# Transformer block: gated linear, forgetting and memory attention, then gated feed-forward

A Trainium2 kernel in Tile, and a series of changes to it. Each change is traced through the code, then its result is given.

The kernel normalises the input, splits operands into high and low `F32R` parts, and forms each product of split operands from three matmuls accumulated in PSUM. In the first half, Python generators are interleaved by `Lanes.run`, which fixes the tensor engine's order under `tc.manual_schedule`; `gate_lane` fills gaps while the memory, gated linear and forgetting attention lanes run. PSUM there is divided into two "pt", two "pm", three "at" and one "o" bank. Vector and scalar instructions evacuate results, GpSimd helps to normalise them, and gates and branch outputs pass through the DRAM tiles `tg_d` and `y_d`. The second half merges the branches, applies the output projection, and runs the feed-forward strips in groups given by `BLOCKS`, adding each group into `acc`; tracked tile reads and writes order these steps.

## The inputs

The reference program's inputs, by name, type and shape:

~~~text
x: float32 [1, 1024, 1024]
mem: float32 [1, 256, 1024]
g_mix: float32 [1, 1024]
w_in: float32 [1, 1024, 6676]
w_gla_a2: float32 [1, 16, 256]
b_gla_a: float32 [1, 256]
g_gla_out: float32 [1, 512]
b_fox_f: float32 [1, 4]
g_fox_q: float32 [1, 128]
g_fox_k: float32 [1, 128]
g_mem: float32 [1, 1024]
w_mem_kv: float32 [1, 1024, 1024]
g_mem_q: float32 [1, 128]
g_mem_k: float32 [1, 128]
b_gate: float32 [1, 3072]
w_branch: float32 [1, 3, 512, 1024]
w_out: float32 [1, 1024, 1024]
g_ffn: float32 [1, 1024]
w_ffn_gate: float32 [1, 1024, 2816]
w_ffn_up: float32 [1, 1024, 2816]
w_ffn_down: float32 [1, 2816, 1024]
~~~

## The kernel

This version passes the check below.

~~~python
from contextlib import ExitStack
import concourse.bass as bass
import concourse.tile as tile
from concourse import mybir
F32 = mybir.dt.float32
F32R = mybir.dt.float32r
AF = mybir.ActivationFunctionType
ALU = mybir.AluOpType
PSUM = bass.MemoryType.PSUM
DRAM = bass.MemoryType.DRAM
P = 128
S = 1024
D = 1024
KT = 8
M = 256
DFF = 2816
NF = DFF // P
EPS = 1e-6
H2 = (slice(0, 512), slice(512, 1024))
BLOCKS = (3, 3, 3, 3, 3, 3, 2, 2)
C_GMIX, C_GMEM, C_GFFN, C_GOUT, C_FQ, C_FK, C_MQ, C_MK, C_BGLA, C_BG, C_BF, NPAR = (
    0, 8, 16, 24, 28, 29, 30, 31, 32, 34, 58, 59)
class Lanes:
    def __init__(self):
        self.t, self.lanes, self.n = 0.0, [], 0
    def add(self, gen, rank, filler=False):
        self.n += 1
        self.lanes.append([(filler, rank, self.n), gen, 0.0, None])
        self.lanes.sort(key=lambda x: x[0])
    def run(self, fillers=False):
        while any(fillers or not x[0][0] for x in self.lanes):
            for x in self.lanes:
                if x[3] is not None and x[3]() is not None:
                    x[2], x[3] = max(x[2], x[3]()), None
            go = [x for x in self.lanes if x[3] is None]
            now = [x for x in go if x[2] <= self.t]
            if not now:
                self.t = min(x[2] for x in go)
                continue
            x = now[0]
            try:
                y = next(x[1])
            except StopIteration:
                self.lanes.remove(x)
                continue
            if callable(y):
                x[3] = y
            else:
                self.t += y[0]
                x[2] = self.t + y[1]
def trunk(tc, xT, memT, wT, wmkv, wmq0, wmq1, wgv, wfox, a2, par, cst, rmask, wbr, wout, wfg, wfu, wfd, outT):
    nc = tc.nc
    root = ExitStack()
    pool = lambda st, name, bufs=1, **kw: st.enter_context(
        tc.tile_pool(name=name, bufs=bufs, reuse_waits="tile", **kw))
    dp = pool(root, "dram", space=DRAM)
    cp = pool(root, "const")
    tg_d = [dp.tile([P, S], F32, name=f"tg_d{j}") for j in range(24)]
    y_d = [dp.tile([P, S], F32, name=f"y_d{j}") for j in range(12)]
    r_d = dp.tile([16, S], F32, name="r_d")
    pr = cp.tile([P, NPAR], F32, name="pr")
    cs = cp.tile([P, 3 * P], F32, name="cs")
    ident = cs[:, 0:P]
    tri = cs[:, P:2 * P]
    ones = cp.tile([P, P], F32, name="ones")
    identr = cp.tile([P, P], F32R, name="identr")
    negr = cp.tile([P, P], F32R, name="negr")
    mhalf = cp.tile([P, 1], F32, name="mhalf")
    hbg = cp.tile([P, 24], F32, name="hbg")
    gs = cp.tile([P, 6], F32, name="gs")
    rc = cp.tile([P, KT], F32, name="rc")
    rbc = cp.tile([P, S], F32, name="rbc")
    def rsqrt_(out, x, n, inv):
        nc.vector.tensor_scalar(out, x, inv, EPS, ALU.mult, ALU.add)
        nc.gpsimd.tensor_tensor(out, out, mhalf.broadcast_to([P, n]), ALU.pow)
    def row_factors(ssqs, pst_col, pst_bc, rcol, rb, tmp):
        for t in range(KT):
            for i, q in enumerate(ssqs):
                nc.tensor.matmul(pst_col[:, t:t + 1], q[:, t * P:(t + 1) * P], ones[:, 0:1], start=i == 0,
                                 stop=i == len(ssqs) - 1)
        rsqrt_(rcol, pst_col[:, :KT], KT, 1.0 / D)
        yield 900, 3200
        for t in range(KT):
            dg = tmp()
            nc.vector.tensor_scalar(dg, ident, rcol[:, t:t + 1], None, ALU.mult)
            nc.tensor.matmul(pst_bc[t // 4][:, (t % 4) * P:(t % 4 + 1) * P], ones, dg, start=True, stop=True)
            yield 214, 0
        for h in range(2):
            nc.scalar.copy(rb[:, H2[h]], pst_bc[h])
    A = ExitStack()
    psA = pool(A, "psA", space=PSUM)
    bank = lambda tag, bufs: psA.tile([P, 512], F32, tag=tag, bufs=bufs, name=tag)
    hp_ = pool(A, "hT")
    hh = [hp_.tile([P, S], F32R, name=f"hh{k}") for k in range(KT)]
    hl = [hp_.tile([P, S], F32R, name=f"hl{k}") for k in range(KT)]
    ts_ = pool(A, "tstage")
    TM = ExitStack()
    tm_ = pool(TM, "tmstage")
    gf = tm_.tile([P, KT, 20], F32, name="gf")
    lanes = Lanes()
    factors = []
    pe = tc.manual_schedule(engines={mybir.EngineType.PE})
    pe.__enter__()
    def t_load(src, cuts=(0, S)):
        raw = ts_.tile([P, S], F32, tag="raw", bufs=2, name="raw")
        hi = ts_.tile([P, S], F32R, tag="whi", bufs=2, name="whi")
        lo = ts_.tile([P, S], F32R, tag="wlo", bufs=2, name="wlo")
        for a, b in zip(cuts, cuts[1:]):
            nc.sync.dma_start(raw[:, a:b], src[:, a:b])
            nc.scalar.copy(hi[:, a:b], raw[:, a:b])
            nc.vector.tensor_tensor(lo[:, a:b], raw[:, a:b], hi[:, a:b].bitcast(F32), ALU.subtract)
        return hi, lo
    def t_mm(ps, hi, lo, k, sl):
        ks = slice(k * P, (k + 1) * P)
        nc.tensor.matmul(ps, hi[:, ks], hh[k][:, sl], start=k == 0, stop=False)
        nc.tensor.matmul(ps, hi[:, ks], hl[k][:, sl], start=False, stop=False)
        nc.tensor.matmul(ps, lo[:, ks], hh[k][:, sl], start=False, stop=k == KT - 1)
    def gate_lane(js):
        for j in js:
            hi, lo = t_load(wT[8 + j])
            z = ts_.tile([P, S], F32, tag="gz", bufs=1, name="gz")
            def evac(sl, ps):
                nc.vector.tensor_tensor(z[:, sl], ps, rbc[:, sl], ALU.mult)
                nc.scalar.activation(z[:, sl], z[:, sl], AF.Tanh, bias=hbg[:, j:j + 1], scale=0.5)
            held = []
            for sl in H2:
                ps = bank("pt", 2)
                for k in range(KT):
                    t_mm(ps, hi, lo, k, sl)
                    yield 640, 0
                held.append((sl, ps))
                if factors or len(held) == 2:
                    yield lambda: factors[0] if factors else None
                    while held:
                        evac(*held.pop(0))
            nc.sync.dma_start(tg_d[j], z)
    def tm_load(src, n):
        raw = tm_.tile([P, 768], F32, tag="raw", bufs=2, name="raw")
        hi = tm_.tile([P, 768], F32R, tag="whi", bufs=5, name="whi")
        lo = tm_.tile([P, 768], F32R, tag="wlo", bufs=5, name="wlo")
        nc.sync.dma_start(raw[:, :n], src)
        nc.scalar.copy(hi[:, :n], raw[:, :n])
        nc.vector.tensor_tensor(lo[:, :n], raw[:, :n], hi[:, :n].bitcast(F32), ALU.subtract)
        return hi, lo
    def strip_lane(src, evac):
        w = [tm_load(src[:, sl], 512) for sl in H2]
        pst = [bank("pm", 2), bank("pm", 2)]
        for k in range(KT):
            hi, lo = (t[:, (k % 4) * P:(k % 4 + 1) * P] for t in w[k // 4])
            for ps, sl in zip(pst, H2):
                nc.tensor.matmul(ps, hi, hh[k][:, sl], start=k == 0, stop=False)
            for ps, sl in zip(pst, H2):
                nc.tensor.matmul(ps, hi, hl[k][:, sl], start=False, stop=False)
            for ps, sl in zip(pst, H2):
                nc.tensor.matmul(ps, lo, hh[k][:, sl], start=False, stop=k == KT - 1)
            yield 1280, 0
        for h, sl in enumerate(H2):
            evac(h, sl, pst[h])
    xh = lambda k, m: hh[k][:, m * P:(m + 1) * P]
    xl = lambda k, m: hl[k][:, m * P:(m + 1) * P]
    def group_lane(src, n, nm, evac, a=xh, b=xl, gate=None):
        w = [tm_load(src[kp], 2 * n) for kp in range(4)]
        for m in range(nm):
            if gate:
                yield lambda m=m: gate(m)
            ps = bank("pm", 2)
            for k in range(KT):
                hi, lo = (t[:, (k % 2) * n:(k % 2 + 1) * n] for t in w[k // 2])
                nc.tensor.matmul(ps[:, :n], a(k, m), hi, start=k == 0, stop=False)
                nc.tensor.matmul(ps[:, :n], a(k, m), lo, start=False, stop=False)
                nc.tensor.matmul(ps[:, :n], b(k, m), hi, start=False, stop=k == KT - 1)
                yield 3 * n / 2.4, 0
            evac(m, ps[:, :n])
    def split_evac(ps, g, hi, lo):
        nc.scalar.activation(hi, ps, AF.Copy, scale=g)
        nc.vector.scalar_tensor_tensor(lo, ps, g, hi.bitcast(F32), ALU.mult, ALU.subtract)
    def head_norm(src, junk, ss):
        nc.scalar.activation(junk, src, AF.Square)
        nc.vector.tensor_reduce(ss, junk.rearrange("p (a b) -> p a b", b=P), mybir.AxisListType.X, ALU.add)
    C = ExitStack()
    cr = pool(C, "cross", side="right")
    kmh = cr.tile([P, 4, M], F32R, name="kmh")
    kml = cr.tile([P, 4, M], F32R, name="kml")
    vmh = cr.tile([P, 2, 512], F32R, name="vmh")
    vml = cr.tile([P, 2, 512], F32R, name="vml")
    st = ExitStack()
    sp = pool(st, "start", side="right")
    nc.gpsimd.memset(ones, 1.0)
    nc.gpsimd.memset(mhalf, -0.5)
    nc.sync.dma_start(pr, par)
    ssq = [sp.tile([P, S], F32, name="ssq"), ts_.tile([P, S], F32, tag="gz", bufs=1, name="ssq_b")]
    ps0 = [[bank("pt", 2), bank("pt", 2)], [bank("pm", 2), bank("pm", 2)]]
    w0 = [t_load(wT[8], (0, 256, S))]
    for k in range(KT):
        xr = sp.tile([P, S], F32, tag="xr", bufs=5, name="xr")
        g = pr[:, C_GMIX + k:C_GMIX + k + 1]
        for sl in H2 if k == 0 else (slice(0, S),):
            nc.sync.dma_start(xr[:, sl], xT[k][:, sl])
            split_evac(xr[:, sl], g, hh[k][:, sl], hl[k][:, sl])
        if k == 0:
            w0.append(t_load(wT[9], (0, 256, S)))
        if k == 1:
            nc.sync.dma_start(cs, cst)
            nc.gpsimd.tensor_copy(identr, ident)
            nc.gpsimd.tensor_copy(negr, cs[:, 2 * P:])
            nc.vector.tensor_scalar(hbg, pr[:, C_BG:C_BG + 24], 0.5, None, ALU.mult)
            nc.vector.tensor_scalar(gs[:, 0:4], pr[:, C_GOUT:C_GOUT + 4], 0.5, None, ALU.mult)
            nc.vector.tensor_scalar(gs[:, 4:5], pr[:, C_FQ:C_FQ + 1], P ** -0.5, None, ALU.mult)
            nc.vector.tensor_scalar(gs[:, 5:6], pr[:, C_MQ:C_MQ + 1], P ** -0.5, None, ALU.mult)
        sq = sp.tile([P, S], F32, tag="sq", bufs=2, name="sq") if k > 1 else ssq[k]
        nc.scalar.activation(sq, xr, AF.Square)
        if k > 1:
            (nc.gpsimd if k % 2 else nc.vector).tensor_tensor(ssq[k % 2], ssq[k % 2], sq, ALU.add)
    for k in range(KT):
        for j in range(2):
            for h, sl in enumerate(H2):
                t_mm(ps0[j][h], *w0[j], k, sl)
    z0 = [sp.tile([P, S], F32, tag="sq", bufs=2, name="z0") for j in range(2)]
    for j in range(2):
        for h, sl in enumerate(H2):
            nc.scalar.copy(z0[j][:, sl], ps0[j][h])
    diag = lambda: cp.tile([P, P], F32, tag="dg", bufs=2, name="dg")
    def start_lane():
        yield 0, 4500
        yield from row_factors(ssq, bank("at", 3), [bank("at", 3), bank("at", 3)], rc, rbc, diag)
        factors.append(lanes.t)
        for j in range(2):
            nc.vector.tensor_tensor(z0[j], z0[j], rbc, ALU.mult)
            nc.scalar.activation(z0[j], z0[j], AF.Tanh, bias=hbg[:, j:j + 1], scale=0.5)
            nc.sync.dma_start(tg_d[j], z0[j])
    mh = sp.tile([P, KT, M], F32R, name="mh")
    ml = sp.tile([P, KT, M], F32R, name="ml")
    rm = cp.tile([P, 2], F32, name="rm")
    mss = sp.tile([P, 2, M], F32, name="mss")
    ma = lambda k, m: mh[:, k, m * P:(m + 1) * P]
    mb = lambda k, m: ml[:, k, m * P:(m + 1) * P]
    def mem_lane():
        for q in range(2):
            mr = sp.tile([P, 4, M], F32, tag="xr", bufs=5, name="mr")
            nc.sync.dma_start(mr, memT[q])
            for kk in range(4):
                k = q * 4 + kk
                split_evac(mr[:, kk, :], pr[:, C_GMEM + k:C_GMEM + k + 1], mh[:, k, :], ml[:, k, :])
            sq = sp.tile([P, 4, M], F32, tag="xr", bufs=5, name="msq")
            nc.scalar.activation(sq, mr, AF.Square)
            nc.vector.tensor_reduce(mss[:, q, :], sq.rearrange("p k m -> p m k"), mybir.AxisListType.X, ALU.add)
        nc.vector.tensor_tensor(mss[:, 0, :], mss[:, 0, :], mss[:, 1, :], ALU.add)
        yield 0, 8000
        ps = bank("at", 3)
        for t in range(2):
            nc.tensor.matmul(ps[:, t:t + 1], mss[:, 0, t * P:(t + 1) * P], ones[:, 0:1], start=True, stop=True)
        rsqrt_(rm, ps[:, :2], 2, 1.0 / D)
        ready = []
        for g in range(2):
            yield lambda g=g: 0 if len(ready) == g else None
            kraw = sp.tile([P, 2, M], F32, tag="kraw", bufs=1, name="kraw")
            kss = cp.tile([P, 4], F32, tag="kss", bufs=1, name="kss")
            def evac(m, ps, kraw=kraw, kss=kss):
                nc.scalar.activation(kraw[:, m, :], ps, AF.Copy, scale=rm[:, m:m + 1])
                junk = cr.tile([P, M], F32, tag="junk", bufs=2, name="junk")
                head_norm(kraw[:, m, :], junk, kss[:, 2 * m:2 * m + 2])
            yield from group_lane(wmkv[2 * g], M, 2, evac, ma, mb)
            def keys(g=g, kraw=kraw, kss=kss):
                rsqrt_(kss, kss, 4, 1.0 / P)
                kv = kraw.rearrange("p m (h c) -> p (m h) c", c=P)
                nc.vector.tensor_tensor(kv, kv, kss.unsqueeze(2).broadcast_to([P, 4, P]), ALU.mult)
                yield 0, 5500
                ps = bank("at", 3)
                for h in range(2):
                    for m in range(2):
                        c = (h * 2 + m) * P
                        nc.tensor.transpose(ps[:, c:c + P], kraw[:, m, h * P:(h + 1) * P], ident)
                fl = lambda t: t[:, 2 * g:2 * g + 2, :].rearrange("p h m -> p (h m)")
                split_evac(ps, pr[:, C_MK:C_MK + 1], fl(kmh), fl(kml))
                ready.append(g)
                yield 430, 0
            lanes.add(keys(), 0)
            def evac(m, ps, g=g):
                sl = slice(g * M, (g + 1) * M)
                split_evac(ps, rm[:, m:m + 1], vmh[:, m, sl], vml[:, m, sl])
            yield from group_lane(wmkv[2 * g + 1], M, 2, evac, ma, mb)
    lanes.add(gate_lane(range(2, 24)), 9, filler=True)
    lanes.add(start_lane(), 0)
    lanes.add(mem_lane(), 1)
    lanes.run()
    assert factors
    st.close()
    CW = ExitStack()
    cw = pool(CW, "crossw", side="right")
    qT = {}
    def mq_evac(grp):
        now = {}
        def evac(m, ps):
            t = m % 4
            if t == 0:
                now["q"] = cw.tile([P, 4, M], F32, tag="qraw", bufs=2, name="qraw")
                now["s"] = cw.tile([P, 8], F32, tag="qss", bufs=2, name="qss")
            q, ss = now["q"], now["s"]
            nc.scalar.activation(q[:, t, :], ps[:, :M], AF.Copy, scale=rc[:, m:m + 1])
            if grp == 0:
                nc.scalar.activation(gf[:, m, :], ps[:, M:M + 20], AF.Copy, scale=rc[:, m:m + 1])
            junk = cr.tile([P, M], F32, tag="junk", bufs=2, name="junk")
            head_norm(q[:, t, :], junk, ss[:, 2 * t:2 * t + 2])
            if t == 3:
                def queries():
                    rsqrt_(ss, ss, 8, 1.0 / P)
                    qv = q.rearrange("p t (h c) -> p (t h) c", c=P)
                    nc.vector.tensor_tensor(qv, qv, ss.unsqueeze(2).broadcast_to([P, 8, P]), ALU.mult)
                    yield 0, 6000
                    for h in range(2):
                        pq = bank("at", 3)
                        for i in range(4):
                            nc.tensor.transpose(pq[:, i * P:(i + 1) * P], q[:, i, h * P:(h + 1) * P], ident)
                        a = cw.tile([P, 512], F32R, tag="qh", bufs=5, name="qh")
                        b = cw.tile([P, 512], F32R, tag="ql", bufs=5, name="ql")
                        split_evac(pq, gs[:, 5:6], a, b)
                        qT[grp * 2 + h, m // 4] = (a, b, lanes.t + 2200)
                        yield 430, 500
                lanes.add(queries(), 0)
        return evac
    crossed = [0]
    def cross_lane(units):
        for h, u in units:
            yield lambda: qT[h, u // 2][2] if (h, u // 2) in qT else None
            qa, qb, _ = qT[h, u // 2]
            ps = bank("at", 3)
            for t in range(2):
                c = ((u % 2) * 2 + t) * P
                o = ps[:, t * M:(t + 1) * M]
                nc.tensor.matmul(o, qa[:, c:c + P], kmh[:, h, :], start=True, stop=False)
                nc.tensor.matmul(o, qa[:, c:c + P], kml[:, h, :], start=False, stop=False)
                nc.tensor.matmul(o, qb[:, c:c + P], kmh[:, h, :], start=False, stop=True)
            mx = cw.tile([P, 2], F32, tag="mx", bufs=3, name="mx")
            sm = cw.tile([P, 2], F32, tag="sm", bufs=3, name="sm")
            pp = cw.tile([P, 2, M], F32, tag="pp", bufs=3, name="pp")
            nc.vector.tensor_reduce(mx, ps.rearrange("p (t m) -> p t m", m=M), mybir.AxisListType.X, ALU.max)
            nc.vector.tensor_scalar(mx, mx, -1.0, None, ALU.mult)
            for t in range(2):
                nc.scalar.activation(pp[:, t, :], ps[:, t * M:(t + 1) * M], AF.Exp, bias=mx[:, t:t + 1],
                                     accum_out=sm[:, t:t + 1])
            nc.vector.reciprocal(sm, sm)
            nc.vector.tensor_tensor(pp, pp, sm.unsqueeze(2).broadcast_to([P, 2, M]), ALU.mult)
            yield 640, 4000
            pt = bank("at", 3)
            for kb in range(2):
                for t in range(2):
                    c = kb * M + t * P
                    nc.tensor.transpose(pt[:, c:c + P], pp[:, t, kb * P:(kb + 1) * P], ident)
            a = cw.tile([P, 512], F32R, tag="pa", bufs=2, name="pa")
            b = cw.tile([P, 512], F32R, tag="pb", bufs=2, name="pb")
            nc.scalar.copy(a, pt)
            nc.vector.tensor_tensor(b, pt, a.bitcast(F32), ALU.subtract)
            yield 430, 2200
            o = bank("o", 1)[:, :M]
            hs = slice(h * P, (h + 1) * P)
            for kb in range(2):
                sl = slice(kb * M, (kb + 1) * M)
                nc.tensor.matmul(o, vmh[:, kb, hs], a[:, sl], start=kb == 0, stop=False)
                nc.tensor.matmul(o, vmh[:, kb, hs], b[:, sl], start=False, stop=False)
                nc.tensor.matmul(o, vml[:, kb, hs], a[:, sl], start=False, stop=kb == 1)
            y = cw.tile([P, M], F32, tag="y", bufs=2, name="y")
            nc.scalar.copy(y, o)
            nc.sync.dma_start(y_d[8 + h][:, u * M:(u + 1) * M], y)
            crossed[0] += 1
            yield 640, 0
    def mq_lane():
        yield from group_lane(wmq0, M + 20, KT, mq_evac(0))
        yield from group_lane(wmq1, M, KT, mq_evac(1), gate=lambda m: 0 if crossed[0] >= (3 if m < 4 else 7) else None)
    units = [(2 * g + h, 2 * hf + u) for g in range(2) for hf in range(2) for h in range(2) for u in range(2)]
    lanes.add(cross_lane(units[0::2]), 0)
    lanes.add(cross_lane(units[1::2]), 0)
    lanes.add(mq_lane(), 2)
    lanes.run()
    CW.close()
    C.close()
    G = ExitStack()
    gp = pool(G, "gla", side="right")
    smask = gp.tile([P, 512], F32, name="smask")
    nc.gpsimd.memset(smask, 1.0)
    nc.gpsimd.memset(smask.rearrange("p (c t) -> p c t", t=64)[:, :, 0:1], 0.0)
    aT = gp.tile([16, S], F32, name="aT")
    a2s = gp.tile([16, M], F32, name="a2s")
    nc.sync.dma_start(a2s, a2)
    at = [gp.tile([P, 512], F32, name=f"at{i}") for i in range(2)]
    for i in range(2):
        nc.gpsimd.memset(at[i], 0.0)
    chunks = lambda t: t.rearrange("p (c t) -> p c t", t=64)
    def gla_lane():
        for h in range(2):
            ps = bank("at", 3)
            for t in range(4):
                nc.tensor.transpose(ps[:16, t * P:(t + 1) * P], gf[:, h * 4 + t, 0:16], ident)
            nc.scalar.copy(aT[:, H2[h]], ps[:16, :])
        yield 860, 1500
        for pair in range(2):
            yield from gla_pair(pair)
    def gla_pair(pair):
        bg = pr[:, C_BGLA + pair:C_BGLA + pair + 1]
        z = gp.tile([P, S], F32, tag="gt", bufs=3, name="z")
        e = gp.tile([P, S], F32, tag="gt", bufs=3, name="e")
        for sl in H2:
            ps = bank("at", 3)
            nc.tensor.matmul(ps, a2s[:, pair * P:(pair + 1) * P], aT[:, sl], start=True, stop=True)
            nc.scalar.activation(e[:, sl], ps, AF.Abs, bias=bg)
            nc.vector.tensor_scalar(z[:, sl], ps, bg, 0.0, ALU.add, ALU.min)
        nc.scalar.activation(e, e, AF.Exp, scale=-1.0)
        nc.scalar.activation(e, e, AF.Ln, bias=1.0)
        nc.vector.tensor_tensor(z, z, e, ALU.subtract)
        cum = gp.tile([P, S], F32, tag="gt", bufs=3, name="cum")
        for sl in H2:
            nc.vector.tensor_tensor_scan(cum[:, sl], smask, z[:, sl], 0.0, ALU.mult, ALU.add)
        last = chunks(cum)[:, :, 63:64]
        dec = gp.tile([P, 16], F32, tag="dec", bufs=2, name="dec")
        nc.scalar.activation(dec, last[:, :, 0], AF.Exp, scale=1.0 / 16)
        yield 1710, 0
        q = gp.tile([P, S], F32, tag="q", name="q")
        kk = gp.tile([P, S], F32, tag="k", name="k")
        ko = gp.tile([P, S], F32, tag="ko", name="ko")
        gv = gp.tile([P, KT, M], F32, tag="gv", name="gv")
        gate = [gp.tile([P, S], F32, tag="gate", bufs=2, name="gate") for h in range(2)]
        def q_evac(h, sl, ps):
            nc.vector.scalar_tensor_tensor(q[:, sl], ps, 0.125, rbc[:, sl], ALU.mult, ALU.mult)
        def k_evac(h, sl, ps):
            nc.vector.tensor_tensor(kk[:, sl], ps, rbc[:, sl], ALU.mult)
        def v_evac(m, ps):
            nc.scalar.activation(gv[:, m, :], ps, AF.Copy, scale=rc[:, m:m + 1])
        yield from strip_lane(wT[pair * 4 + 1], k_evac)
        yield from strip_lane(wT[pair * 4 + 0], q_evac)
        eb = gp.tile([P, S], F32, tag="gt", bufs=3, name="eb")
        nc.vector.tensor_tensor(chunks(eb), last.broadcast_to([P, 16, 64]), chunks(cum), ALU.subtract)
        nc.scalar.activation(eb, eb, AF.Exp, scale=1.0 / 16)
        nc.vector.tensor_tensor(ko, kk, eb, ALU.mult)
        ec = gp.tile([P, S], F32, tag="gt", bufs=3, name="ec")
        nc.scalar.activation(ec, cum, AF.Exp, scale=-1.0 / 16)
        nc.vector.tensor_tensor(kk, kk, ec, ALU.mult)
        ea = gp.tile([P, S], F32, tag="gt", bufs=3, name="ea")
        nc.scalar.activation(ea, cum, AF.Exp, scale=1.0 / 16)
        nc.vector.tensor_tensor(q, q, ea, ALU.mult)
        yield from group_lane(wgv[pair], M, KT, v_evac)
        for h in range(2):
            def g_evac(hf, sl, ps, gt=gate[h]):
                th = gp.tile([P, 512], F32, tag="th", name="th")
                nc.vector.tensor_tensor(gt[:, sl], ps, rbc[:, sl], ALU.mult)
                nc.scalar.activation(th, gt[:, sl], AF.Tanh, scale=0.5)
                nc.vector.scalar_tensor_tensor(gt[:, sl], th, 1.0, gt[:, sl], ALU.add, ALU.mult)
            yield from strip_lane(wT[pair * 4 + 2 + h], g_evac)
        kot = gp.tile([P, KT, P], F32, tag="kot", name="kot")
        for hf in range(2):
            ps = bank("at", 3)
            for t in range(4):
                c = (hf * 4 + t) * P
                nc.tensor.transpose(ps[:, t * P:(t + 1) * P], ko[:, c:c + P], ident)
            nc.scalar.copy(kot[:, hf * 4:hf * 4 + 4, :].rearrange("p t c -> p (t c)"), ps)
            yield 430, 0
        s_c = gp.tile([P, P], F32, tag="state", bufs=10, name="state")
        nc.gpsimd.memset(s_c, 0.0)
        ends = []
        for hf in range(2):
            osb = gp.tile([P, 2, 4, P], F32, tag="osb", name="osb")
            oss = gp.tile([P, 8], F32, tag="oss", bufs=2, name="oss")
            t0 = hf * 4
            for h in range(2):
                r = slice(h * 64, h * 64 + 64)
                ps = bank("at", 3)
                for i in range(4):
                    tok = slice((t0 + i) * P, (t0 + i + 1) * P)
                    nc.tensor.matmul(ps[:, i * P:(i + 1) * P], kk[r, tok], q[r, tok], start=True, stop=True)
                nc.vector.copy_predicated(at[h].rearrange("p (a b) -> p a b", b=P),
                                          tri.unsqueeze(1).broadcast_to([P, 4, P]).bitcast(mybir.dt.uint32),
                                          ps.rearrange("p (a b) -> p a b", b=P))
                yield 860, 0
            pcs = []
            for c in range(2):
                r = slice(c * 64, c * 64 + 64)
                yield 0, 600
                pc = bank("at", 3)
                for i in range(4):
                    for h in range(2):
                        nc.tensor.matmul(pc[h * 64:h * 64 + 64, i * P:(i + 1) * P], kot[r, t0 + i, h * 64:h * 64 + 64],
                                         gv[r, t0 + i, h * P:(h + 1) * P], start=True, stop=True)
                pcs.append(pc)
                yield 1720, 0
            states = [s_c]
            for i in range(8):
                sn = gp.tile([P, P], F32, tag="state", bufs=10, name="state")
                c = t0 * 2 + i
                nc.vector.scalar_tensor_tensor(sn, s_c, dec[:, c:c + 1], pcs[i % 2][:, i // 2 * P:(i // 2 + 1) * P],
                                               ALU.mult, ALU.add)
                s_c = sn
                states.append(sn)
            yield 0, 1200
            for h in range(2):
                po = bank("at" if h else "o", 3 if h else 1)
                for i in range(4):
                    o = po[:, i * P:(i + 1) * P]
                    nc.tensor.matmul(o, at[h][:, i * P:(i + 1) * P], gv[:, t0 + i, h * P:(h + 1) * P], start=True, stop=False)
                    for c in range(2):
                        tok = (t0 + i) * P + c * 64
                        nc.tensor.matmul(o[c * 64:c * 64 + 64, :], q[h * 64:h * 64 + 64, tok:tok + 64],
                                         states[2 * i + c][h * 64:h * 64 + 64, :], start=False, stop=True)
                    yield 640, 300
                nc.scalar.copy(osb[:, h, :, :].rearrange("p b c -> p (b c)"), po)
                junk = gp.tile([P, 512], F32, tag="th", name="junk")
                nc.scalar.activation(junk, po, AF.Square)
                nc.vector.tensor_reduce(oss[:, h * 4:h * 4 + 4], junk.rearrange("p (a b) -> p a b", b=P),
                                        mybir.AxisListType.X, ALU.add)
            def out_norm(hf=hf, osb=osb, oss=oss):
                rsqrt_(oss, oss, 8, 1.0 / P)
                ov = osb.rearrange("p a b c -> p (a b) c")
                nc.vector.tensor_tensor(ov, ov, oss.unsqueeze(2).broadcast_to([P, 8, P]), ALU.mult)
                yield 0, 7000
                for h in range(2):
                    ps = bank("at", 3)
                    for t in range(4):
                        nc.tensor.transpose(ps[:, t * P:(t + 1) * P], osb[:, h, t, :], ident)
                    gsl = gate[h][:, H2[hf]]
                    hd = pair * 2 + h
                    nc.vector.scalar_tensor_tensor(gsl, ps, gs[:, hd:hd + 1], gsl, ALU.mult, ALU.mult)
                    nc.sync.dma_start(y_d[hd][:, H2[hf]], gsl)
                    yield 430, 300
                ends.append(lanes.t)
            lanes.add(out_norm(), 0)
        yield lambda: 0 if len(ends) == 2 else None
    lanes.add(gla_lane(), 1)
    lanes.run()
    G.close()
    F = ExitStack()
    fp = pool(F, "fox", side="right")
    ffr = fp.tile([P, KT, 16], F32, name="ffr")
    nc.vector.tensor_copy(ffr.rearrange("p t (j h) -> p t j h", h=4),
                          gf[:, :, 16:20].unsqueeze(2).broadcast_to([P, KT, 4, 4]))
    done = [0]
    qkv = [{"q": [], "k": [], "v": []} for h in range(4)]
    def forget_lane():
        z, e, rmk = (fp.tile([P, S], F32, tag="sc", bufs=3, name=f"fb{i}")[:16, :] for i in range(3))
        bf = pr[:16, C_BF:C_BF + 1]
        for sl, t0 in zip(H2, (0, 4)):
            ps = bank("at", 3)
            for t in range(4):
                nc.tensor.transpose(ps[:16, t * P:(t + 1) * P], ffr[:, t0 + t, :], ident)
            nc.scalar.activation(e[:, sl], ps[:16, :], AF.Abs, bias=bf)
            nc.vector.tensor_scalar(z[:, sl], ps[:16, :], bf, 0.0, ALU.add, ALU.min)
        nc.sync.dma_start(rmk, rmask)
        nc.scalar.activation(e, e, AF.Exp, scale=-1.0)
        nc.scalar.activation(e, e, AF.Ln, bias=1.0)
        nc.vector.tensor_tensor(z, z, e, ALU.subtract)
        nc.vector.tensor_tensor(z[:, 1:], z[:, 1:], rmk[:, :S - 1], ALU.mult)
        nc.vector.memset(e[:, S - 1:], 0.0)
        nc.vector.tensor_tensor_scan(e[:, S - 2::-1], rmk[:, S - 2::-1], z[:, S - 1:0:-1], 0.0, ALU.mult, ALU.add)
        nc.sync.dma_start(r_d, e)
        yield 860, 0
    def fox_evac(h):
        now, out = {}, qkv[h]
        def evac(m, ps):
            t = m % 4
            if t == 0:
                now["raw"] = fp.tile([P, 4, M], F32, tag="qk", bufs=2, name="qk")
                now["ss"] = fp.tile([P, 8], F32, tag="ss", bufs=2, name="ss")
                out["v"].append((fp.tile([P, 4, P], F32R, tag="vh", bufs=3, name="vh"),
                                 fp.tile([P, 4, P], F32R, tag="vl", bufs=3, name="vl")))
            raw, ss = now["raw"], now["ss"]
            r = rc[:, m:m + 1]
            nc.scalar.activation(raw[:, t, :], ps[:, :M], AF.Copy, scale=r)
            split_evac(ps[:, M:], r, out["v"][-1][0][:, t, :], out["v"][-1][1][:, t, :])
            junk = fp.tile([P, M], F32, tag="junk", bufs=2, name="junk")
            head_norm(raw[:, t, :], junk, ss[:, 2 * t:2 * t + 2])
            if t == 3:
                def queries_keys():
                    rsqrt_(ss, ss, 8, 1.0 / P)
                    rv = raw.rearrange("p t (h c) -> p (t h) c", c=P)
                    nc.vector.tensor_tensor(rv, rv, ss.unsqueeze(2).broadcast_to([P, 8, P]), ALU.mult)
                    yield 0, 6500
                    for w, (nm, g, bufs) in enumerate((("q", gs[:, 4:5], 2), ("k", pr[:, C_FK:C_FK + 1], 3))):
                        ps2 = bank("at", 3)
                        for i in range(4):
                            nc.tensor.transpose(ps2[:, i * P:(i + 1) * P], raw[:, i, w * P:(w + 1) * P], ident)
                        a = fp.tile([P, 512], F32R, tag=nm + "h", bufs=bufs, name=nm + "h")
                        b = fp.tile([P, 512], F32R, tag=nm + "l", bufs=bufs, name=nm + "l")
                        split_evac(ps2, g, a, b)
                        out[nm].append((a, b, lanes.t + 2200))
                        yield 430, 500
                lanes.add(queries_keys(), 1)
        return evac
    def fox_proj_lane():
        for h in range(4):
            def gate(m, h=h):
                if m % 4:
                    return 0
                return 0 if done[0] >= (4 * h - 2 if m == 0 else 4 * h) else None
            yield from group_lane(wfox[h], 384, KT, fox_evac(h), gate=gate)
    def fox_lane():
        tail = None
        for h in range(4):
            for j in range(4):
                kvq = qkv[h]
                yield lambda: kvq["k"][j // 2][2] if len(kvq["k"]) > j // 2 else None
                W = (j + 1) * M
                R = fp.tile([P, 512 if j < 2 else S], F32, tag="R0" if j < 2 else "R1", bufs=1, name="R")
                nc.sync.dma_start(R[:, :W], r_d[j * 4 + h:j * 4 + h + 1, :W].broadcast_to([P, W]))
                pp = []
                for t in range(2):
                    i = 2 * j + t
                    w = (i + 1) * P
                    qa, qb = (a[:, (i % 4) * P:(i % 4 + 1) * P] for a in kvq["q"][i // 4][:2])
                    sc = fp.tile([P, S], F32, tag="sc", bufs=3, name="sc")
                    mx = fp.tile([P, 4], F32, tag="mx", bufs=4, name="mx")
                    sm = mx[:, 3:4]
                    nch = (w + 511) // 512
                    for c in range(nch):
                        n = min(512, w - c * 512)
                        ka, kb = kvq["k"][c][:2]
                        ps = bank("at", 3)
                        nc.tensor.matmul(ps[:, :n], qa, ka[:, :n], start=True, stop=False)
                        if c == nch - 1:
                            nc.tensor.matmul(ps[:, n - P:n], identr, negr, start=False, stop=False)
                        nc.tensor.matmul(ps[:, :n], qa, kb[:, :n], start=False, stop=False)
                        nc.tensor.matmul(ps[:, :n], qb, ka[:, :n], start=False, stop=True)
                        cc = slice(c * 512, c * 512 + n)
                        nc.vector.tensor_tensor_reduce(sc[:, cc], ps[:, :n], R[:, cc], 1.0,
                                                       -3.0e38 if c == 0 else mx[:, c - 1:c], ALU.add, ALU.max, mx[:, c:c + 1])
                        yield 3 * max(n, 256) / 2.4 + 54, 0
                    nc.vector.tensor_scalar(mx[:, 2:3], mx[:, nch - 1:nch], -1.0, None, ALU.mult)
                    nc.scalar.activation(sc[:, :w], sc[:, :w], AF.Exp, bias=mx[:, 2:3], accum_out=sm)
                    nc.vector.reciprocal(sm, sm)
                    nc.vector.tensor_scalar(sc[:, :w], sc[:, :w], sm, None, ALU.mult)
                    pp.append(sc)
                if tail:
                    tail()
                    yield 640, 0
                yield 0, 1500 + 4.2 * W
                o = bank("o", 1)[:, :M]
                wait = []
                for kp in range(j + 2):
                    if kp <= j:
                        pt = bank("at", 3)
                        n = 512 if kp < j else 384
                        for kb in range(2):
                            for t in range(2):
                                if kp == j and kb == 1 and t == 0:
                                    continue
                                c = kb * M + t * P if n == 512 or kb == 0 else M
                                ks = (2 * kp + kb) * P
                                nc.tensor.transpose(pt[:, c:c + P], pp[t][:, ks:ks + P], ident)
                        a = fp.tile([P, 512], F32R, tag="pa", bufs=2, name="pa")
                        b = fp.tile([P, 512], F32R, tag="pb", bufs=2, name="pb")
                        nc.scalar.copy(a[:, :n], pt[:, :n])
                        nc.vector.tensor_tensor(b[:, :n], pt[:, :n], a[:, :n].bitcast(F32), ALU.subtract)
                        def pv(h=h, j=j, kp=kp, n=n, a=a, b=b, o=o, v=kvq["v"]):
                            for kb in range(2):
                                va, vb = (x[:, (2 * kp + kb) % 4, :] for x in v[(2 * kp + kb) // 4])
                                sl = slice(kb * M, min(n, kb * M + M))
                                oo = o if sl.stop - sl.start == M else o[:, P:]
                                nc.tensor.matmul(oo, va, a[:, sl], start=kp == 0 and kb == 0, stop=False)
                                nc.tensor.matmul(oo, va, b[:, sl], start=False, stop=False)
                                nc.tensor.matmul(oo, vb, a[:, sl], start=False, stop=kp == j and kb == 1)
                            if kp == j:
                                y = fp.tile([P, M], F32, tag="y", bufs=2, name="y")
                                nc.scalar.copy(y, o)
                                nc.sync.dma_start(y_d[4 + h][:, j * M:(j + 1) * M], y)
                        wait.append((pv, lanes.t + 428 + 2000))
                        yield 428, 0
                    if kp:
                        pv, at_ = wait[kp - 1]
                        if kp == j + 1:
                            tail = pv
                        else:
                            yield lambda: at_
                            pv()
                            yield 640, 0
                done[0] += 1
        yield 0, 1500
        tail()
        yield 640, 0
    lanes.add(forget_lane(), 0)
    lanes.add(fox_lane(), 0)
    lanes.add(fox_proj_lane(), 2)
    lanes.run()
    F.close()
    TM.close()
    lanes.run(True)
    pe.__exit__(None, None, None)
    def load_split(pl, src, n, tag, rb, hb, lb=None):
        raw = pl.tile([P, n], F32, tag=tag + "r", bufs=rb, name="raw")
        nc.sync.dma_start(raw, src)
        hi = pl.tile([P, n], F32R, tag=tag + "h", bufs=hb, name="hi")
        lo = pl.tile([P, n], F32R, tag=tag + "l", bufs=lb or hb, name="lo")
        nc.scalar.copy(hi, raw)
        nc.vector.tensor_tensor(lo, raw, hi.bitcast(F32), ALU.subtract)
        return hi, lo
    def mm3(pst, hi, lo, xs, first, last):
        for ps, (a, _) in zip(pst, xs):
            nc.tensor.matmul(ps, hi, a, start=first, stop=False)
        for ps, (_, b) in zip(pst, xs):
            nc.tensor.matmul(ps, hi, b, start=False, stop=False)
        for ps, (a, _) in zip(pst, xs):
            nc.tensor.matmul(ps, lo, a, start=False, stop=last)
    wp = pool(root, "wstage", side="right")
    load_w = lambda src: load_split(wp, src, S, "w", 2, 3, 2)
    Y = ExitStack()
    yp = pool(Y, "y", side="right")
    A.close()
    ps8 = pool(root, "ps8", space=PSUM)
    bank8 = lambda: ps8.tile([P, 512], F32, tag="ps", bufs=8, name="ps")
    ap_ = pool(root, "acc")
    acc = [ap_.tile([P, S], F32, name=f"acc{k}") for k in range(KT)]
    BM = ExitStack()
    mp = pool(BM, "merged")
    mgh = [mp.tile([P, S], F32R, name=f"mgh{k}") for k in range(KT)]
    mgl = [mp.tile([P, S], F32R, name=f"mgl{k}") for k in range(KT)]
    tp = pool(BM, "tg")
    for n, br in enumerate((2, 0, 1)):
        ys = [load_split(yp, y_d[br * 4 + k], S, "y", 2, 6) for k in range(4)]
        for jj in range(4):
            hi, lo = load_w(wbr[br, jj])
            for j2 in range(2):
                j = jj * 2 + j2
                tg = tp.tile([P, S], F32, tag="tg", bufs=2, name="tg")
                nc.sync.dma_start(tg, tg_d[br * 8 + j])
                pst = [bank8(), bank8()]
                for k in range(4):
                    c = (j2 * 4 + k) * P
                    mm3(pst, hi[:, c:c + P], lo[:, c:c + P], [(ys[k][0][:, s], ys[k][1][:, s]) for s in H2], k == 0, k == 3)
                for h, s in enumerate(H2):
                    if n == 0:
                        nc.vector.scalar_tensor_tensor(acc[j][:, s], tg[:, s], 1.0, pst[h], ALU.add, ALU.mult)
                    else:
                        nc.vector.scalar_tensor_tensor(tg[:, s], tg[:, s], 1.0, pst[h], ALU.add, ALU.mult)
                        nc.gpsimd.tensor_tensor(acc[j][:, s], acc[j][:, s], tg[:, s], ALU.add)
                    if n == 2:
                        nc.scalar.activation(mgh[j][:, s], acc[j][:, s], AF.Copy, scale=0.5)
                        nc.vector.scalar_tensor_tensor(mgl[j][:, s], acc[j][:, s], 0.5, mgh[j][:, s].bitcast(F32),
                                                       ALU.mult, ALU.subtract)
    Y.close()
    rp = pool(root, "resid", side="right")
    h2h = [rp.tile([P, S], F32R, name=f"h2h{k}") for k in range(KT)]
    h2l = [rp.tile([P, S], F32R, name=f"h2l{k}") for k in range(KT)]
    ssq = tp.tile([P, S], F32, tag="tg", bufs=2, name="ssq2")
    for j in range(KT):
        nc.sync.dma_start(acc[j], xT[j])
        hi, lo = load_w(wout[j])
        pst = [bank8(), bank8()]
        for k in range(KT):
            mm3(pst, hi[:, k * P:(k + 1) * P], lo[:, k * P:(k + 1) * P], [(mgh[k][:, s], mgl[k][:, s]) for s in H2],
                k == 0, k == KT - 1)
        g = pr[:, C_GFFN + j:C_GFFN + j + 1]
        for h, s in enumerate(H2):
            nc.vector.tensor_tensor(acc[j][:, s], acc[j][:, s], pst[h], ALU.add)
            split_evac(acc[j][:, s], g, h2h[j][:, s], h2l[j][:, s])
        sq = tp.tile([P, S], F32, tag="tg", bufs=2, name="sq") if j else ssq
        nc.scalar.activation(sq, acc[j], AF.Square)
        if j:
            nc.gpsimd.tensor_tensor(ssq, ssq, sq, ALU.add)
    rc2 = cp.tile([P, KT], F32, name="rc2")
    for _ in row_factors([ssq], bank8(), [bank8(), bank8()], rc2, rbc, diag):
        pass
    BM.close()
    fw = pool(root, "ffn")
    f = 0
    for b, nb in enumerate(BLOCKS):
        ah, al, dw = [], [], []
        for i in range(nb):
            pp = []
            for w in (wfg, wfu):
                hi, lo = load_w(w[f + i])
                pst = [bank8(), bank8()]
                for k in range(KT):
                    mm3(pst, hi[:, k * P:(k + 1) * P], lo[:, k * P:(k + 1) * P],
                        [(h2h[k][:, s], h2l[k][:, s]) for s in H2], k == 0, k == KT - 1)
                pp.append(pst)
            raw = fw.tile([P, S], F32, tag="dr", bufs=2, name="raw")
            nc.sync.dma_start(raw, wfd[f + i])
            dh = fw.tile([P, S], F32R, tag="dh", bufs=3, name="dh")
            dl = fw.tile([P, S], F32R, tag="dl", bufs=3, name="dl")
            nc.scalar.copy(dh, raw)
            nc.vector.tensor_tensor(dl, raw, dh.bitcast(F32), ALU.subtract)
            dw.append((dh, dl))
            th = fw.tile([P, S], F32R, tag="ah", bufs=3, name="ah")
            tl = fw.tile([P, S], F32R, tag="al", bufs=3, name="al")
            for h, s in enumerate(H2):
                ga = fw.tile([P, 512], F32, tag="ga", bufs=2, name="ga")
                up = fw.tile([P, 512], F32, tag="up", bufs=2, name="up")
                nc.vector.tensor_tensor(ga, pp[0][h], rbc[:, s], ALU.mult)
                nc.scalar.activation(ga, ga, AF.Silu)
                nc.vector.tensor_tensor(up, pp[1][h], rbc[:, s], ALU.mult)
                nc.vector.tensor_tensor(up, up, ga, ALU.mult)
                nc.scalar.copy(th[:, s], up)
                nc.vector.tensor_tensor(tl[:, s], up, th[:, s].bitcast(F32), ALU.subtract)
            ah.append(th)
            al.append(tl)
        for j in range(KT):
            pst = [bank8(), bank8()]
            for i in range(nb):
                mm3(pst, dw[i][0][:, j * P:(j + 1) * P], dw[i][1][:, j * P:(j + 1) * P],
                    [(ah[i][:, s], al[i][:, s]) for s in H2], i == 0, i == nb - 1)
            for h, s in enumerate(H2):
                nc.vector.tensor_tensor(acc[j][:, s], acc[j][:, s], pst[h], ALU.add)
                if b == len(BLOCKS) - 1:
                    nc.sync.dma_start(outT[j][:, s], acc[j][:, s])
        f += nb
    root.close()
def kernel(**inputs):
    import numpy as np
    import concourse.bacc as bacc
    from concourse.bass_utils import run_bass_kernel_spmd
    a = {n: np.asarray(v) for n, v in inputs.items()}
    cc = np.ascontiguousarray
    def strips(w):
        k, n = w.shape[0] // P, w.shape[1] // P
        return cc(w.reshape(k, P, n, P).transpose(2, 1, 0, 3)).reshape(n, P, k * P)
    def group(w):
        return cc(w.reshape(4, 2, P, w.shape[1]).transpose(0, 2, 1, 3)).reshape(4, P, 2 * w.shape[1])
    cols = lambda v: cc(v.reshape(-1, P).T)
    w = a["w_in"][0]
    gq, gk, gv, gg, ga1 = w[:, 0:256], w[:, 256:512], w[:, 512:1024], w[:, 1024:1536], w[:, 1536:1552]
    fq, fk, fv, ff = w[:, 1552:2064], w[:, 2064:2576], w[:, 2576:3088], w[:, 3088:3092]
    mq, bg = w[:, 3092:3604], w[:, 3604:]
    sl = lambda v, i, n=P: v[:, i * n:(i + 1) * n]
    idx = np.arange(P)
    cst = np.zeros((P, 3 * P), np.float32)
    cst[:, :P] = np.eye(P)
    cst[:, P:2 * P] = (idx[:, None] <= idx[None, :]) & (idx[:, None] // 64 == idx[None, :] // 64)
    cst[:, 2 * P:] = np.where(idx[None, :] > idx[:, None], -1e30, 0.0)
    rmask = np.repeat((np.arange(S)[None, :] < np.arange(1, 5)[:, None] * M - 1).astype(np.float32), 4, axis=0)
    bf = np.zeros((P, 1), np.float32)
    bf[:16, 0] = np.tile(a["b_fox_f"][0], 4)
    par = np.concatenate([cols(a["g_mix"][0]), cols(a["g_mem"][0]), cols(a["g_ffn"][0]), cols(a["g_gla_out"][0]),
                          cols(a["g_fox_q"][0]), cols(a["g_fox_k"][0]), cols(a["g_mem_q"][0]), cols(a["g_mem_k"][0]),
                          cols(a["b_gla_a"][0]), cols(a["b_gate"][0]), bf], axis=1)
    ins = {
        "xT": cc(a["x"][0].T).reshape(KT, P, S),
        "memT": cc(a["mem"][0].T.reshape(2, 4, P, M).transpose(0, 2, 1, 3)),
        "wT": np.concatenate([strips(np.concatenate([sl(gq, p), sl(gk, p), sl(gg, 2 * p), sl(gg, 2 * p + 1)], axis=1))
                              for p in range(2)] + [strips(bg)]),
        "wmkv": np.stack([group(sl(a["w_mem_kv"][0], g, M)) for g in (0, 2, 1, 3)]),
        "wmq0": group(np.concatenate([mq[:, :M], ga1, ff], axis=1)),
        "wmq1": group(mq[:, M:]),
        "wgv": np.stack([group(sl(gv, p, M)) for p in range(2)]),
        "wfox": np.stack([group(np.concatenate([sl(fq, h), sl(fk, h), sl(fv, h)], axis=1)) for h in range(4)]),
        "a2": cc(a["w_gla_a2"][0]),
        "par": cc(par),
        "cst": cst,
        "rmask": rmask,
        "wbr": cc(a["w_branch"][0].reshape(3, 4, P, 4, 2, P).transpose(0, 3, 2, 4, 1, 5)).reshape(3, 4, P, S),
        "wout": strips(a["w_out"][0]),
        "wfg": strips(a["w_ffn_gate"][0]),
        "wfu": strips(a["w_ffn_up"][0]),
        "wfd": cc(a["w_ffn_down"][0]).reshape(NF, P, D),
    }
    nc = bacc.Bacc("TRN2", target_bir_lowering=False, num_devices=1)
    aps = [nc.dram_tensor(f"in_{n}", v.shape, mybir.dt.from_np(v.dtype), kind="ExternalInput").ap()
           for n, v in ins.items()]
    aps.append(nc.dram_tensor("outT", (KT, P, S), F32, kind="ExternalOutput").ap())
    with tile.TileContext(nc, schedule_with_timeline_sim=True) as tc:
        trunk(tc, *aps)
    r = run_bass_kernel_spmd(nc, [{f"in_{n}": v for n, v in ins.items()}], core_ids=[0])
    return cc(r.results[0]["outT"].reshape(D, S).T).reshape(1, S, D)
~~~

## The check

Each version is built for the chip and then run in the instruction-level simulator with its race detector on. The run must end, and the outputs must be finite and agree with the reference within bounds. A version can fail by a data race (a PSUM bank conflict among them), a semaphore race, a deadlock, NaN or inf, wrong values, a read of memory that it has not written, or a refusal by the build. The simulator fills memory that was never written with NaN and refuses most reads of bytes that still belong to an earlier tile. Tile gives a tile its slot at its first write; tiles of one tag take their slots in the order in which the code first writes them, while other ready work may be reordered; a deadlock over slots is found when the kernel is built.

## Change 1, to the kernel above

~~~diff
--- before.py
+++ after.py
@@ -105,13 +105,13 @@
         raw = ts_.tile([P, S], F32, tag="raw", bufs=2, name="raw")
         hi = ts_.tile([P, S], F32R, tag="whi", bufs=2, name="whi")
         lo = ts_.tile([P, S], F32R, tag="wlo", bufs=2, name="wlo")
-        for a, b in zip(cuts, cuts[1:]):
-            nc.sync.dma_start(raw[:, a:b], src[:, a:b])
-            nc.scalar.copy(hi[:, a:b], raw[:, a:b])
-            nc.vector.tensor_tensor(lo[:, a:b], raw[:, a:b], hi[:, a:b].bitcast(F32), ALU.subtract)
+        nc.sync.dma_start(raw, src)
+        nc.scalar.copy(hi, raw)
+        nc.vector.tensor_tensor(lo, raw, hi.bitcast(F32), ALU.subtract)
         return hi, lo
-    def t_mm(ps, hi, lo, k, sl):
-        ks = slice(k * P, (k + 1) * P)
+    def t_mm(ps, hi, lo, k, sl, kw=None):
+        kw = k if kw is None else kw
+        ks = slice(kw * P, (kw + 1) * P)
         nc.tensor.matmul(ps, hi[:, ks], hh[k][:, sl], start=k == 0, stop=False)
         nc.tensor.matmul(ps, hi[:, ks], hl[k][:, sl], start=False, stop=False)
         nc.tensor.matmul(ps, lo[:, ks], hh[k][:, sl], start=False, stop=k == KT - 1)
@@ -156,9 +156,10 @@
             yield 1280, 0
         for h, sl in enumerate(H2):
             evac(h, sl, pst[h])
+        yield 0, 1600
     xh = lambda k, m: hh[k][:, m * P:(m + 1) * P]
     xl = lambda k, m: hl[k][:, m * P:(m + 1) * P]
-    def group_lane(src, n, nm, evac, a=xh, b=xl, gate=None):
+    def group_lane(src, n, nm, evac, a=xh, b=xl, gate=None, pace=0):
         w = [tm_load(src[kp], 2 * n) for kp in range(4)]
         for m in range(nm):
             if gate:
~~~

The change makes `t_load` fill `raw`, `hi` and `lo` whole regardless of `cuts`, adds unused parameters to `t_mm` and `group_lane`, and ends `strip_lane` with a pause. Two things are to be checked: whether each `t_mm` reads the same weight columns, fully written, and whether the tensor-engine order with other lanes' matmuls placed in that pause can be met with the "pt", "pm" and "at" banks.

Both callers of `t_mm` pass `ps`, `hi`, `lo`, `k` and `sl`, so `kw` is None and becomes `k`. `ks` is then columns `k * P` to `(k + 1) * P`, and k from 0 to 7 covers 0 to 1023. `t_load` writes all 1024 columns of `raw`, `hi` and `lo`, one instruction each, issued ahead of the matmuls. The columns read are the same ones, and all are written.

`strip_lane` is called only in `gla_pair`, and `yield 0, 1600` follows both `evac` calls. The readers of its two "pm" banks are therefore issued before another lane runs, and so are the readers of earlier "at" banks. No `out_norm` lane is alive then, since each pair ends on `len(ends) == 2`.

Only `gate_lane` can fill the pause, with three steps of 640 on the "pt" banks. `factors` is already set, so each half is evacuated before the next "pt" bank is written. Open groups lie in different banks, and no matmul waits on a reader ordered behind it.

Verdict: it passes the check.

Result: the version passed the check.

## Change 2, to the kernel above

~~~diff
--- before.py
+++ after.py
@@ -98,7 +98,6 @@
     tm_ = pool(TM, "tmstage")
     gf = tm_.tile([P, KT, 20], F32, name="gf")
     lanes = Lanes()
-    factors = []
     pe = tc.manual_schedule(engines={mybir.EngineType.PE})
     pe.__enter__()
     def t_load(src, cuts=(0, S)):
@@ -119,20 +118,13 @@
         for j in js:
             hi, lo = t_load(wT[8 + j])
             z = ts_.tile([P, S], F32, tag="gz", bufs=1, name="gz")
-            def evac(sl, ps):
-                nc.vector.tensor_tensor(z[:, sl], ps, rbc[:, sl], ALU.mult)
-                nc.scalar.activation(z[:, sl], z[:, sl], AF.Tanh, bias=hbg[:, j:j + 1], scale=0.5)
-            held = []
             for sl in H2:
                 ps = bank("pt", 2)
                 for k in range(KT):
                     t_mm(ps, hi, lo, k, sl)
                     yield 640, 0
-                held.append((sl, ps))
-                if factors or len(held) == 2:
-                    yield lambda: factors[0] if factors else None
-                    while held:
-                        evac(*held.pop(0))
+                nc.vector.tensor_tensor(z[:, sl], ps, rbc[:, sl], ALU.mult)
+                nc.scalar.activation(z[:, sl], z[:, sl], AF.Tanh, bias=hbg[:, j:j + 1], scale=0.5)
             nc.sync.dma_start(tg_d[j], z)
     def tm_load(src, n):
         raw = tm_.tile([P, 768], F32, tag="raw", bufs=2, name="raw")
@@ -188,7 +180,7 @@
     nc.gpsimd.memset(ones, 1.0)
     nc.gpsimd.memset(mhalf, -0.5)
     nc.sync.dma_start(pr, par)
-    ssq = [sp.tile([P, S], F32, name="ssq"), ts_.tile([P, S], F32, tag="gz", bufs=1, name="ssq_b")]
+    ssq = [sp.tile([P, S], F32, name=f"ssq{i}") for i in range(2)]
     ps0 = [[bank("pt", 2), bank("pt", 2)], [bank("pm", 2), bank("pm", 2)]]
     w0 = [t_load(wT[8], (0, 256, S))]
     for k in range(KT):
@@ -223,7 +215,6 @@
     def start_lane():
         yield 0, 4500
         yield from row_factors(ssq, bank("at", 3), [bank("at", 3), bank("at", 3)], rc, rbc, diag)
-        factors.append(lanes.t)
         for j in range(2):
             nc.vector.tensor_tensor(z0[j], z0[j], rbc, ALU.mult)
             nc.scalar.activation(z0[j], z0[j], AF.Tanh, bias=hbg[:, j:j + 1], scale=0.5)
@@ -250,16 +241,14 @@
         for t in range(2):
             nc.tensor.matmul(ps[:, t:t + 1], mss[:, 0, t * P:(t + 1) * P], ones[:, 0:1], start=True, stop=True)
         rsqrt_(rm, ps[:, :2], 2, 1.0 / D)
-        ready = []
         for g in range(2):
-            yield lambda g=g: 0 if len(ready) == g else None
             kraw = sp.tile([P, 2, M], F32, tag="kraw", bufs=1, name="kraw")
             kss = cp.tile([P, 4], F32, tag="kss", bufs=1, name="kss")
             def evac(m, ps, kraw=kraw, kss=kss):
                 nc.scalar.activation(kraw[:, m, :], ps, AF.Copy, scale=rm[:, m:m + 1])
                 junk = cr.tile([P, M], F32, tag="junk", bufs=2, name="junk")
                 head_norm(kraw[:, m, :], junk, kss[:, 2 * m:2 * m + 2])
-            yield from group_lane(wmkv[2 * g], M, 2, evac, ma, mb)
+            yield from group_lane(wmkv[g], M, 2, evac, ma, mb)
             def keys(g=g, kraw=kraw, kss=kss):
                 rsqrt_(kss, kss, 4, 1.0 / P)
                 kv = kraw.rearrange("p m (h c) -> p (m h) c", c=P)
@@ -272,18 +261,17 @@
                         nc.tensor.transpose(ps[:, c:c + P], kraw[:, m, h * P:(h + 1) * P], ident)
                 fl = lambda t: t[:, 2 * g:2 * g + 2, :].rearrange("p h m -> p (h m)")
                 split_evac(ps, pr[:, C_MK:C_MK + 1], fl(kmh), fl(kml))
-                ready.append(g)
                 yield 430, 0
             lanes.add(keys(), 0)
+        for g in range(2):
             def evac(m, ps, g=g):
                 sl = slice(g * M, (g + 1) * M)
                 split_evac(ps, rm[:, m:m + 1], vmh[:, m, sl], vml[:, m, sl])
-            yield from group_lane(wmkv[2 * g + 1], M, 2, evac, ma, mb)
+            yield from group_lane(wmkv[2 + g], M, 2, evac, ma, mb)
     lanes.add(gate_lane(range(2, 24)), 9, filler=True)
     lanes.add(start_lane(), 0)
     lanes.add(mem_lane(), 1)
     lanes.run()
-    assert factors
     st.close()
     CW = ExitStack()
     cw = pool(CW, "crossw", side="right")
@@ -831,7 +819,7 @@
         "memT": cc(a["mem"][0].T.reshape(2, 4, P, M).transpose(0, 2, 1, 3)),
         "wT": np.concatenate([strips(np.concatenate([sl(gq, p), sl(gk, p), sl(gg, 2 * p), sl(gg, 2 * p + 1)], axis=1))
                               for p in range(2)] + [strips(bg)]),
-        "wmkv": np.stack([group(sl(a["w_mem_kv"][0], g, M)) for g in (0, 2, 1, 3)]),
+        "wmkv": np.stack([group(sl(a["w_mem_kv"][0], g, M)) for g in range(4)]),
         "wmq0": group(np.concatenate([mq[:, :M], ga1, ff], axis=1)),
         "wmq1": group(mq[:, M:]),
         "wgv": np.stack([group(sl(gv, p, M)) for p in range(2)]),
~~~

The change removes the `factors` and `ready` waits, gives `ssq` two tiles of its own, and runs both key groups of `wmkv` before the value groups. Two things are to be checked: whether `row_factors` writes `rbc` before any `gate_lane` evacuation reads it, and whether the single `kraw` and `kss` slots are released by `keys` without depending on tensor-engine work ordered behind their next writers.

`start_lane`, due at 4500, runs after eight gate steps of 640, at 5120, and yields `900, 3200`; it is due again at 9220. At 6020 `gate_lane` issues its read of `rbc[:, sl]`, ahead of `nc.scalar.copy(rb[:, H2[h]], pst_bc[h])`. A run would read unwritten bytes.

The second key group's `evac` needs the one `kraw` slot, which the first `keys` frees with transposes delayed by 5500. Value matmuls come ahead of those transposes and need a third "pm" bank of 2, one of which that `evac` must first read. Scheduling would close a circle.

Both faults come after pool placement, since the pools close inside `trunk` and scheduling is done on leaving the `TileContext`. "start" needs `ssq` 8 KiB, "xr" 20, "sq" 8, `mh` and `ml` 16, `mss` 2, `kraw` 2: 56 per partition. Open beside it are "hT" 64, "tstage" 28, "tmstage" 36.6, "cross" 18 and "const" about 8.5, together 155. The Trainium skill ("SBUF — State Buffer") gives about 208 KiB usable, leaving under 53. "start" does not fit, and the build refuses it.

Verdict: the build refuses it.

Result: the version was refused by the build.

~~~text
ValueError: Not enough space for pool "start" with 56 kb per partition, max_allocated=0 in MemoryType.SB. There was 52.6875 kb per partition left
  Pool allocated at kernel.py:54
  line 842, in kernel: trunk(tc, *aps)
  line 788, in trunk: root.close()
~~~

## Change 3, to the kernel above

~~~diff
--- before.py
+++ after.py
@@ -17,7 +17,8 @@
 NF = DFF // P
 EPS = 1e-6
 H2 = (slice(0, 512), slice(512, 1024))
-BLOCKS = (3, 3, 3, 3, 3, 3, 2, 2)
+BLOCKS = (3, 3, 3, 3, 3, 2, 2, 2, 1)
+WARM = 9
 C_GMIX, C_GMEM, C_GFFN, C_GOUT, C_FQ, C_FK, C_MQ, C_MK, C_BGLA, C_BG, C_BF, NPAR = (
     0, 8, 16, 24, 28, 29, 30, 31, 32, 34, 58, 59)
 class Lanes:
~~~

The change splits the feed-forward strips into nine `BLOCKS` entries, the last holding one strip, and defines a constant `WARM`. Two things are to be checked: whether the entries sum to `NF`, so that `f` reaches every strip of `wfg`, `wfu` and `wfd` once, and whether a block with `nb` of one starts and stops its `mm3` group correctly before the final `acc` goes to `outT`.

The entries are five 3s, three 2s and one 1, which make 15 + 6 + 1 = 22, and `NF` is 2816 // 128 = 22. `f` starts at 0 and grows by `nb`, so the last block begins at 21 and `w[f + i]` and `wfd[f + i]` reach strips 0 to 21 once each. The largest block is still 3, equal to the `bufs=3` of "dh", "dl", "ah" and "al". `WARM` is read by no line.

In the last block `i` takes only the value 0, so the down loop's `mm3` gets first and last both true. Each of the two banks receives three matmuls: `hi` with `start=first`, `hi` with the low activation part, and `lo` with `stop=last`. That is one complete group per bank, made of freshly written `dw[0]`, `ah[0]` and `al[0]`.

The store is guarded by `b == len(BLOCKS) - 1`, now `b == 8`, which is that one-strip block. `nc.vector.tensor_tensor(acc[j][:, s], acc[j][:, s], pst[h], ALU.add)` writes the same columns that the following `dma_start` reads, so `outT` receives `acc` with all 22 strips added.

Verdict: it passes the check.

Result: the version passed the check.
